# A change to a kernel

A Trainium2 kernel in raw Bass. Each change is traced through the code before it is run; then its result is given, and at the end why.

## The inputs

From the reference program:

~~~python
D_MODEL = 2048
BATCH = 1
SEQ = 256
DEPTH = 1
HEAD_DIM = 128
ATTN_WIDTH = 3 * D_MODEL // 4
N_ATTN_HEADS = ATTN_WIDTH // HEAD_DIM
ATTN_GROUPS = ((128, 1), (512, 4), (2048, 16))
N_GROUPS = len(ATTN_GROUPS)
HEADS_PER_GROUP = N_ATTN_HEADS // N_GROUPS
ATTN_OUT_WIDTH = HEADS_PER_GROUP * HEAD_DIM
BAND = 128
ROPE_THETA = 10000.0
POOL_WIDTH = D_MODEL // 4
POOL_WINDOWS = (2, 4, 8, 16)
POOL_GROUP = POOL_WIDTH // len(POOL_WINDOWS)
IN_WIDTH = 3 * ATTN_WIDTH + POOL_WIDTH + 2 * D_MODEL
PEER_HEADS = 8
PEER_QUERY_DIM = 256
PEER_HALF = PEER_QUERY_DIM // 2
PEER_N_KEYS = 128
PEER_N_EXPERTS = PEER_N_KEYS * PEER_N_KEYS
PEER_TOPK = 16
PEER_CHUNK = 128
EPS = 1e-6
CTX_LEN = 256
GRID_W = 64
DA_HEADS = 8
DA_HALF = HEAD_DIM // 2
MLA_HEADS = 8
MLA_NOPE = 128
MLA_ROPE = 64
MLA_V = 128
Q_RANK = 384
KV_RANK = 256
ROPE_DIM = 64
ROPE_BASE = 10000.0
D_FF = 5632
CONV_W = 3
N_MOD = 6
Q_BLOCK = 128
DA_WIDTH = DA_HEADS * HEAD_DIM
MLA_WIDTH = MLA_HEADS * MLA_V
def setup_inputs(seed=0):
    out = dict(first_inputs(seed))
    for name, value in second_inputs(seed + 1).items():
        if name != "x":
            out[name + "_2"] = value
    return out
def setup_inputs(seed=0):
    import zlib
    import numpy as np
    out = dict(_drawn_inputs(seed))
    spreads = {}
    factors = {'ada_b': 3.513,
     'norm1_g': 8.0,
     'pool_scale': 3.372,
     'norm2_g': 6.858,
     'final_g': 2.877,
     'norm1_w_2': 7.817,
     'q_norm_w_2': 8.0,
     'kv_norm_w_2': 8.0,
     'w_uq_2': 3.122,
     'lambda_q1_2': 4.538,
     'lambda_q2_2': 8.0,
     'lambda_k2_2': 8.0,
     'subln_w_2': 17.28,
     'norm2_w_2': 3.768,
     'conv_b_2': 8.0}
    for name, (base, spread) in spreads.items():
        noise = np.random.default_rng([zlib.crc32(name.encode()), seed]).standard_normal(out[name].shape)
        drawn = base * np.exp(spread * noise) if base else spread * noise
        out[name] = jnp.asarray(drawn.astype(out[name].dtype))
    for name, factor in factors.items():
        out[name] = (out[name] * factor).astype(out[name].dtype)
    return out
~~~

## The kernel

This version passes the check below. Parts that the changes do not touch are left out, as marked.

~~~python
from contextlib import ExitStack
import numpy as np
import concourse.bass as bass
from concourse import mybir
ALU = mybir.AluOpType
ACT = mybir.ActivationFunctionType
AX = mybir.AxisListType.X
F32 = mybir.dt.float32
F32R = mybir.dt.float32r
U32 = mybir.dt.uint32
BF16 = mybir.dt.bfloat16
P = 128
T = 256
D = 2048
KC = D // P
EPS = 1e-6
# ... lines 17 to 29 left out
NG = 8
TURNS = NG - 1
# ... lines 32 to 35 left out
TA = CTX + T
# ... lines 37 to 41 left out
RING = 4
# ... lines 43 to 47 left out
WIDE_QK = 16
ROWS_AHEAD = 2
GATE_ROWS = (7, 7, 5, 7, 6, 6, 6, 6)
ROW_SLOT = [r % 2 for r in range(14)] + [j % 4 for j in range(26)] + [(3, 0, 1)[j % 3] for j in range(12)] + \
    [j % 2 for j in range(12)]
ROW_TURN = [ROW_SLOT[:r].count(ROW_SLOT[r]) for r in range(64)]
TWO_SLOTS = ROW_SLOT.count(0)
# ... lines 55 to 68 left out
OUTS = {}
# ... lines 70 to 73 left out
    OUTS[_name] = _t
# ... lines 75 to 88 left out
for _name, _n in (("mask0", 3 * P), ("mask1", 3 * T), ("cos1", T), ("sin1", T), ("perm1", P),
                  ("ident", P), ("cos2", T), ("sin2", T), ("perm2", P), ("iota", P), ("rcount", 4 * T), ("ones", P)):
# ... lines 91 to 100 left out
    _t += _n
N_VEC = _t
NORMS = (("a1", KC, T, D, True), ("kv", 2, TA, 2 * P, False), ("q", 3, T, 3 * P, False))
NORM_AT = {n[0]: i for i, n in enumerate(NORMS)}
# ... lines 105 to 111 stand in the diff
X_BY_DVE = (3, 7, 11, 15)
X_OF_ACT = {"b1": 0, "a2": 12, "ctx": 24, "b2": 40}
X_OF_DVE = {"b1": 0, "a2": 4, "b2": 8}
def before(name, what):
# ... lines 116 to 121 left out
class Chain:
    def __init__(self, eng, sem):
        self.eng, self.sem, self.n, self.turn = eng, sem, 0, None
# ... lines 125 to 139 left out
    def leave(self, turns):
        base, _, per = self.turn
        assert self.n == per, (self.n, per)
        self.n, self.turn = base + per * turns, None
def build_program(nc, A, out):
    with ExitStack() as ctx:
        def sb(name, shape, dt=F32):
            return ctx.enter_context(nc.sbuf_tensor(name, shape, dt))
        def sem(name):
            return ctx.enter_context(nc.semaphore(name))
# ... lines 150 to 159 left out
        rs = sb("rs", [P, TA])
# ... lines 161 to 163 left out
        cb = sb("cb", [P, 2, D])
# ... lines 165 to 170 left out
        ps = ctx.enter_context(nc.psum_tensor("ps", [P, 8, 512], F32))
        gates_dram = nc.dram_tensor("gates_scratch", (NG, P, NBLK, 16 * BLK), F32, kind="Internal").ap()
        def room(kb, *shape, dt=F32):
            n = int(np.prod(shape))
            at = int(kb * 256)
            assert at + n <= 105 * 256, (kb, shape)
            v = arena[:, at:at + n]
            if dt is not F32:
                v = v.bitcast(dt)
            if len(shape) == 2:
                return v.rearrange("p (a b) -> p a b", a=shape[0])
            if len(shape) == 3:
                return v.rearrange("p (a b c) -> p a b c", a=shape[0], b=shape[1])
            return v
        def cst(name):
            return const[:, CONST[name][0]:CONST[name][1]]
# ... lines 187 to 225 left out
        junk_wo = room(72, D)
# ... lines 227 to 241 left out
        G = room(64, NBLK, 16 * BLK)
        WP = split_room("w_parts", 80 + APART, DEEP, PB * P)
        junk = ps[:, 4:8, :].rearrange("p a b -> p (a b)")
# ... lines 245 to 251 stand in the diff
        q2 = room(0, H2, T)
        k2 = room(8, H2, TA)
        v2 = room(24, 4, H2 * P)
# ... lines 255 to 258 left out
        spare2 = cb[:, 1, 64:]
# ... lines 260 to 264 left out
        mix = cb[:, :, :].rearrange("p a (b c) -> p (a b) c", c=T)
# ... lines 266 to 300 left out
        acc_full = sem("acc_full")
# ... lines 302 to 310 left out
        ctx_in = sem("ctx_in")
# ... lines 312 to 339 left out
        sq_ready = sem("sq_ready")
        sum_ready = sem("sum_ready")
        mean_ready = sem("mean_ready")
        root_ready = sem("root_ready")
# ... lines 344 to 349 stand in the diff
        score_ready = sem("score_ready")
        score_copied = sem("score_copied")
        topf_ready = sem("topf_ready")
        ids_spread = sem("ids_spread")
# ... lines 354 to 389 left out
        def _(sp):
            def load(slot, src, made, n=D):
                if made is not None:
                    sp.wait_ge(acc_full, made)
                sp.dma_start(ring[:, slot % RING, 0:n], src).then_inc(w_slot[slot % RING], 16)
            sp.dma_start(cb[:, 0, :], A["c"]).then_inc(c_in, 16)
            def rows(k):
                for j in range(2):
                    r = 2 * k + j
                    if r >= 4:
                        sp.wait_ge(a0_used, r - 3)
                    sp.dma_start(ada0[r % 4], A["ada"][16 * j + k]).then_inc(a0_slot[r % 4], 16)
            rows(0)
            sp.dma_start(hT[:], A["x"]).then_inc(x_in, 16)
            sp.dma_start(cst("ones"), A["const"][:, CONST["ones"][0]:]).then_inc(const_in, 16)
            sp.dma_start(vec[:], A["vec"]).then_inc(const_in, 16)
            rows(1)
            for k in range(KC):
# ... lines 408 to 418 stand in the diff
                for t in range(16):
                    if name == "wo" and t < RING:
                        load(t, src[t], OUTS["branch"] + 4 * (t + RING + 1))
                    else:
                        load(t, src[t], OUTS[name] + t + 1 - RING)
            for name, src in (("ahead", A["peer_down"]), ("first", A["peer_up"])):
                for t in range(16):
                    load(t, src[t], OUTS[name] + t + 1 - RING)
            first = OUTS["peer"] + 1 - RING
            with sp.Fori(0, TURNS) as i:
                for u in range(32):
                    src = A["peer_down"] if u < 16 else A["peer_up"]
                    load(u, src[i * 16 + (16 + u % 16)], i * 32 + (first + u))
            first = OUTS["q2"] + 1 - RING
            with sp.Fori(0, 3) as i:
# ... lines 434 to 451 left out
            with sp.Fori(0, KC - 1) as i:
                for u in range(RING):
                    if u < 3:
                        sp.wait_ge(piece_used, i * 11 + (PIECES - 1 + USED["down"] + 3 * u + 3))
                    load(u, A["w_down_2"][i * 4 + (4 + u)], None if u < 3 else i + (OUTS["down"] + 1), 11 * P)
            for b in range(4):
                sp.wait_ge(final_ready, KC + 4 * (b + 1))
                sp.dma_start(out[:, 4 * b:4 * b + 4, :], hT[:, 4 * b:4 * b + 4, :]).then_inc(out_done, 16)
            sp.wait_ge(out_done, 64)
        @block.gpsimd
        def _(pool_e):
            def ada_load(tile, slot, src):
                pool_e.wait_ge(a_free, tile + 1)
                pool_e.dma_start(ada[:, slot, :], src).then_inc(a_slot[slot], 16)
            pool_e.wait_ge(a0_used, 32)
            for r in range(64):
                if row_free(r) is not None:
                    pool_e.wait_ge(a_free, row_free(r))
                elif ROW_SLOT[r] >= 2:
                    pool_e.wait_ge(acc_full, OUTS["gate"])
                pool_e.dma_start(row_room[ROW_SLOT[r]], A["ada"][32 + r]).then_inc(a_slot[ROW_SLOT[r]], 16)
            pool_e.wait_ge(a_free, TWO + 64)
            pool_e.wait_ge(acc_full, OUTS["branch"])
            pool_e.dma_start(cb[:, 0, :], A["c_2"]).then_inc(c2_in, 16)
            pool_e.dma_start(cb[:, 1, :], A["c_ctx_2"]).then_inc(c2_in, 16)
            for u in range(12):
                ada_load(64 + u, u % 2, A["ada"][96 + u])
            pool_e.wait_ge(acc_full, OUTS["wq"])
            pool_e.dma_start(keys, A["keys"]).then_inc(keys_in, 16)
            for n in range(NBLK):
                pool_e.wait_ge(g_copied, OHB + OHB * (n + 1))
                pool_e.dma_start(G0[n // 8][:, n % 8, :], stage[n % 2][:, 0:16, :].rearrange("p c t -> p (c t)"))\
                    .then_inc(g0_in[n % 2], 16)
                pool_e.dma_start(gates_dram[1:, :, n, :].rearrange("g p f -> p g f"),
                                 stage[n % 2][:, 16:, :].rearrange("p (g c) t -> p g (c t)", g=TURNS))\
                    .then_inc(g_stored[n % 2], 16)
            pool_e.wait_ge(at_ready, 16 + TWO)
            for j in range(2):
                pool_e.wait_ge(g_stored[j], 16 * NBLK // 2)
            pool_e.dma_start(cb[:, 0, :], A["c_2"]).then_inc(c2_in, 16)
            pool_e.dma_start(cb[:, 1, :], A["c_ctx_2"]).then_inc(c2_in, 16)
            pool_e.dma_start(G, gates_dram[1]).then_inc(g_in, 16)
            def turn_loads(i, last=False):
                for u in range(12):
                    ada_load(i * 12 + (76 + u), u % 2, A["ada"][i * 12 + (108 + u)])
                    if u == 7 and not last:
                        pool_e.wait_ge(at_ready, i * 16 + (32 + TWO))
                        pool_e.dma_start(G, gates_dram[i + 2]).then_inc(g_in, 16)
            with pool_e.Fori(0, TURNS - 1) as i:
                turn_loads(i)
            turn_loads(TURNS - 1, last=True)
            pool_e.wait_ge(acc_full, OUTS["peer"] + 32 * (TURNS - 1) + 16)
            pool_e.dma_start(ctxT, A["ctx"]).then_inc(ctx_in, 16)
        @block.scalar
        def _(act):
            ch = Chain(act, act_done)
            def act_fn(*a, **k):
                return nc.scalar.activation(*a, **k)
            def norm(name, src, sqd, dst, shift=None, cols=T, high_to=None, also_high=None):
                i, n = NORM_AT[name], NORMS[NORM_AT[name]][1]
                for b in range(max(1, n // 4)):
                    w = min(4, n)
                    act_fn(sqd[:, 4 * b:4 * b + w, :], src[:, 4 * b:4 * b + w, :], ACT.Square).then_inc(squared, 1)
                act.wait_ge(var_ready, i + 1)
                act_fn(rs[:, 0:cols], rs[:, 0:cols], ACT.Sqrt).then_inc(std_ready, 1)
# ... lines 517 to 526 left out
            def square(dst, src, **k):
                act_fn(dst, src, ACT.Square, **k).then_inc(sq_ready, 1)
            def root(name, **k):
                act.wait_ge(mean_ready, RUN[name] + 1)
                act_fn(rs[:, 0:T], rs[:, 0:T], ACT.Sqrt, **k).then_inc(root_ready, 1)
# ... lines 532 to 547 left out
            def high(parts, stage_name, i, per, u, slot, n=PIECES * PB, pieces=PIECES, fresh=False):
                for j in range(pieces):
# ... lines 550 to 555 left out
                    else:
                        act.wait_ge(acc_full, full)
# ... lines 558 to 563 left out
            act_fn(cb[:, 0, :], cb[:, 0, :], ACT.Silu).then_inc(c_silu, 1)
            act.wait_ge(x_in, 16)
            for b in range(4):
                act_fn(X[:, 4 * b:4 * b + 4, :], hT[:, 4 * b:4 * b + 4, :], ACT.Square).then_inc(squared, 1)
            act.wait_ge(var_ready, 1)
            act_fn(rs[:, 0:T], rs[:, 0:T], ACT.Sqrt).then_inc(std_ready, 1)
# ... lines 570 to 582 left out
            def bank_out(b):
                act.wait_ge(acc_full, WIDE_QK)
# ... lines 585 to 594 left out
            for u in range(WIDE_QK, 24):
                tile_in("qk", 0, 0, u + 2)
                high(W1, "qk", 0, 0, u + 2, (u + 2) % RING)
                act.wait_ge(acc_full, u + 1)
                act_fn(qk[:, u, :], ps[:, u % BANKS, 0:T], ACT.Copy).then_inc(acc_free, 1)
            def v_out(m):
                o = OUTS["v"] + 2 * m + 1
                act.wait_ge(acc_full, o + 1)
# ... lines 603 to 612 left out
            for k in range(36):
                o = OUTS["gate"] + k + (4 if k > MIX_AFTER else 0)
                act.wait_ge(acc_full, o + 1)
# ... lines 616 to 624 left out
                if k == MIX_AFTER:
                    for g in range(4):
                        o = OUTS["gate"] + MIX_AFTER + 1 + g
                        act.wait_ge(acc_full, o + 1)
# ... lines 629 to 653 left out
            act_fn(cb[:, 0, :], cb[:, 0, :], ACT.Silu).then_inc(c_silu, 1)
            act_fn(cb[:, 1, :], cb[:, 1, :], ACT.Silu).then_inc(c_silu, 1)
# ... lines 656 to 680 left out
            for n in range(16):
# ... lines 682 to 685 left out
                act.wait_ge(acc_full, o + 1)
# ... lines 687 to 690 left out
            def hold(n):
                o = OUTS["ahead"] + n
                act.wait_ge(acc_full, o + 1)
# ... lines 694 to 755 left out
            for u in range(1, 17):
# ... lines 757 to 759 left out
                else:
                    tile_in("peer", 0, 32, u - 15)
                    high(WP, "peer", 0, 32, u - 15, u - 15)
                if u == 6:
                    act.wait_ge(c2_in, 64)
                    act_fn(cb[:, 0, :], cb[:, 0, :], ACT.Silu).then_inc(c_silu, 1)
                    act_fn(cb[:, 1, :], cb[:, 1, :], ACT.Silu).then_inc(c_silu, 1)
            def gelu(i, u):
# ... lines 768 to 773 stand in the diff
                        tile_in("peer", i, 32, u + 1)
                        high(WP, "peer", i, 32, u + 1, (u + 1) % RING)
                    if u <= 16:
# ... lines 777 to 782 stand in the diff
                        high(W2, "q2", 0, 0, u - 30, u - 30, fresh=True)
            def squares_of(c):
                act.wait_ge(acc_free, BANKS + OUTS["peer"] + 32 * (TURNS - 1) + 16 + c + 1)
                square(sq_h[:, c, :], hT[:, c, :])
                square(sq_g[:, c, :], hT[:, c, :], scale=vc("final_g")[:, c:c + 1])
            with act.Fori(0, TURNS - 1) as i:
                peer_turn(i)
            peer_turn(TURNS - 1, last=True)
            root_table()
            squares_of(KC - 1)
# ... lines 793 to 801 stand in the diff
                if len(to.shape) == 3:
                    src = src.rearrange("p (a b) -> p a b", a=to.shape[1])
                return act_fn(to, src, ACT.Copy)
            def root_of(name, cols):
                act.wait_ge(var_ready, NORM_AT[name] + 1)
                act_fn(rs[:, 0:cols], rs[:, 0:cols], ACT.Sqrt).then_inc(std_ready, 1)
            for n in range(31):
# ... lines 809 to 814 left out
                if n == 2:
                    root("ctx")
# ... lines 817 to 832 left out
                elif u % 2:
                    act.wait_ge(acc_full, OUTS[name] + u + 1)
# ... lines 835 to 837 left out
                if n == 15:
                    act.wait_ge(acc_free, BANKS + OUTS["c2"] + 6)
                    act_fn(sq_kv, ckv, ACT.Square).then_inc(squared, 1)
                    act_fn(sq_q, cq, ACT.Square).then_inc(squared, 1)
# ... lines 842 to 872 left out
            for s in range(32 + 1):
# ... lines 874 to 879 left out
                if s in (17, 18):
                    four = slice(4 * (s - 17), 4 * (s - 17) + 4)
                    act.wait_ge(o_copied, 8 + 16)
                    act_fn(sq8[:, four, :], mix[:, four, :], ACT.Square).then_inc(sub_sq, 1)
# ... lines 884 to 908 left out
            def gate_row(i, p):
                act.wait_ge(acc_full, i * U + (OUTS["up"] + 2 * p + 1))
# ... lines 911 to 950 left out
        def _(pe):
            mm = nc.tensor.matmul
            ones, ident = cst("ones"), cst("ident")
# ... lines 954 to 986 left out
            def split_tile(name, i, per, u, to, parts, high, low, slot=None):
                for j in range(PIECES):
# ... lines 989 to 991 left out
                    ins.then_inc(piece_used if j < PIECES - 1 else acc_full, 1)
            def split_pair(name, i, per, parts, to, high, low, x_low, halves=1):
                for j in range(PIECES):
# ... lines 995 to 999 left out
                    for half in range(halves):
                        pe.wait_ge(xl_ready, x_low + halves * j + half + 1)
                        for t in range(2):
                            for b in range(n * half, n * half + n):
                                k = PB * j + b
                                w_high = parts[:, PIECES * t + j, b * P:(b + 1) * P]
                                mm(to[t], w_high, high(k), start=(k == 0), stop=False)
                                mm(to[t], w_high, low(k), start=False, stop=False)
                                ins = mm(to[t], ring_low[:, t, k * P:(k + 1) * P], high(k), start=False,
                                         stop=(k == KC - 1))
                            if half == halves - 1:
                                if j == PIECES - 1:
                                    ins.then_inc(acc_full, 1)
# ... lines 1013 to 1015 left out
                                    ins.then_inc(piece_used, PIECES - 1)
            def sum_squares(name, c, ready, sqd, b=4, last=False):
                pe.wait_ge(sq_ready, SQUARES[name] + ready)
# ... lines 1019 to 1024 stand in the diff
            def split_summed(name, parts, high, low, run, first=0):
                for u in range(first, 16):
                    bank(OUTS[name] + u)
                    split_tile(name, 0, 0, u, ps[:, (OUTS[name] + u) % BANKS, 0:T], parts,
                               lambda k: high[:, k, :], lambda k: low[:, k, :])
                    if u >= 2 and run not in SUMS_ADDED:
                        sum_squares(run, u - 2, u - 1, sq1)
                if run in SUMS_ADDED:
                    sum_added(run, sq1)
                for c in range(ADDED, KC):
                    sum_squares(run, c, c + 1, sq1, last=(c == KC - 1))
            def split_values(name, i, per, m, bank_of, parts, high, low, tbs, turn=0):
                for t in range(2):
                    u = 2 * m + t
                    for j in range(PIECES):
# ... lines 1040 to 1052 left out
                        ins.then_inc(piece_used if j < PIECES - 1 else acc_full, 1)
# ... lines 1054 to 1056 left out
            for k in range(KC):
                pe.wait_ge(x1_ready, k + 1)
                for j in range(PIECES):
# ... lines 1060 to 1068 left out
                    ins.then_inc(piece_used if j < PIECES - 1 else acc_full, 1)
            for u in range(WIDE_QK, 24):
                pe.wait_ge(acc_free, BANKS + 2 * (u - WIDE_QK + 1) if u < WIDE_QK + BANKS else u + 1)
# ... lines 1072 to 1117 left out
            for k in range(36):
                o = OUTS["gate"] + k + (4 if k > MIX_AFTER else 0)
                one(TILES["gate"] + k, o,
                    lambda s, b: blocks(ps[:, b, 0:T], s, KC, lambda c: X[:, c, :]).then_inc(acc_full, 1))
                if k == MIX_AFTER:
                    pe.wait_ge(pooled, 1)
                    for g in range(4):
                        o = OUTS["gate"] + MIX_AFTER + 1 + g
                        bank(o)
                        mm(ps[:, o % BANKS, 0:T], mixw[:, g, :], pads[2][:, g, PAD:], start=True, stop=True)\
                            .then_inc(acc_full, 1)
# ... lines 1129 to 1138 left out
            for t in range(8):
                src = attn if t % 2 == 0 else pool
                pe.wait_ge(w_slot[t % RING], 16 * ((TILES["branch"] + t) // RING + 1))
                for n in range(4):
                    o = OUTS["branch"] + 4 * t + n
                    bank(o)
                    blocks(ps[:, o % BANKS, 0:T], t, 4, lambda c: src[:, c, :], at=4 * n).then_inc(acc_full, 1)
            split_pair("wo", 0, 0, WO, [ps[:, (OUTS["wo"] + t) % BANKS, 0:T] for t in range(2)],
                       lambda k: GH[:, k, :], lambda k: GL[:, k, :], 4)
            split_summed("wo", WO, GH, GL, "b1", 2)
            def keys_of(h):
# ... lines 1150 to 1152 left out
                for tb in range(2):
                    for j in range(2):
                        c = 2 * h + j
                        ins = mm(ps[:, 4 + h % 2, (2 * tb + j) * P:(2 * tb + j + 1) * P],
# ... lines 1157 to 1162 stand in the diff
                o = OUTS["wq"] + n
                bank(o)
                split_tile("wq", 0, 0, n, ps[:, o % BANKS, 0:T], WP, lambda k: XH[:, k, :], lambda k: XL[:, k, :])
# ... lines 1166 to 1175 left out
            def ahead(u, ks=range(KC)):
# ... lines 1177 to 1183 left out
                if ks[-1] == KC - 1:
                    ins.then_inc(acc_full, 1)
# ... lines 1186 to 1202 left out
            for u in range(16):
                bank(OUTS["first"] + u)
                for j in range(PIECES):
# ... lines 1206 to 1210 left out
                    ins.then_inc(piece_used if j < PIECES - 1 else acc_full, 1)
            def expert_tile(i, u):
                pe.wait_ge(acc_free, i * 32 + (OUTS["peer"] + u + 1))
                xh, xl = (XH, XL) if u < 16 else (ATH, ATL)
                for j in range(PIECES):
                    if u == 16:
                        pe.wait_ge(at_ready, i * 16 + (16 + PB * (j + 1) + TWO))
                    ins = piece(ps[:, u % BANKS, 0:T], WP, (PIECES * u + j) % DEEP,
                                i * (32 * PIECES) + (16 + SPLIT["peer"] + PIECES * u + j + 1),
                                u % RING, PB * j, PB * j, PB, lambda k: xh[:, k, :], lambda k: xl[:, k, :], KC)
                    ins.then_inc(piece_used if j < PIECES - 1 else acc_full, 1)
            def sum_both(c):
                sum_squares("a2", c, 2 * c + 2, sq_h)
                sum_squares("a2", c, 2 * c + 2, sq_g, b=5, last=(c == KC - 1))
            for i in range(TURNS - 1):
                for u in range(32):
                    expert_tile(i, u)
            for u in range(32):
                expert_tile(TURNS - 1, u)
            sum_added("a2", sq_h)
# ... lines 1231 to 1240 stand in the diff
            pe.wait_ge(xl_ready, X_LOW["ctx"] + 4)
            for n in range(6):
                o, lo = OUTS["c2"] + n, 0 if n < 3 else CTX
# ... lines 1244 to 1254 left out
            def turn_rope(n):
# ... lines 1256 to 1258 left out
                mm(ps[:, 4 + n % 2, 0:w], cst("perm2"), src, start=True, stop=True).then_inc(rotated, 1)
# ... lines 1260 to 1270 left out
            for t in range(4):
                tile = TILES["uq"] + t
                pe.wait_ge(w_slot[tile % RING], 16 * (tile // RING + 1))
                for n in range(4):
                    o = OUTS["uq"] + 4 * t + n
                    bank(o)
                    blocks(ps[:, o % BANKS, 0:T], tile, 3, lambda k: cq[:, k, :], at=3 * n).then_inc(acc_full, 1)
# ... lines 1278 to 1283 left out
            for t in range(2):
                tile = TILES["ukv"] + t
                pe.wait_ge(w_slot[tile % RING], 16 * (tile // RING + 1))
                for n in range(8):
# ... lines 1288 to 1293 left out
                    ins.then_inc(acc_full, 1)
# ... lines 1295 to 1330 left out
            for s in range(32 + 1):
# ... lines 1332 to 1337 left out
                if s in (19, 21):
# ... lines 1339 to 1341 left out
                        pe.wait_ge(sub_var, b)
                    for j in range(2):
                        ins = mm(ps[:, 1 + 2 * j, :], ones, sq8[:, 4 * b + 2 * j:4 * b + 2 * j + 2, :],
                                 start=True, stop=True)
# ... lines 1346 to 1351 stand in the diff
                for u in range(first, U):
                    pe.wait_ge(acc_free, i * U + (OUTS["up"] + 2 * (u // 2) + 2))
                    for j in range(PIECES):
                        ins = piece(ps[:, (OUTS["up"] + u) % BANKS, 0:T], WF, (PIECES * u + j) % DEEP,
                                    i * (U * PIECES) + (16 + SPLIT["up"] + PIECES * u + j + 1),
                                    u % RING, PB * j, PB * j, PB, lambda k: XH[:, k, :], lambda k: XL[:, k, :], KC)
                        ins.then_inc(piece_used if j < PIECES - 1 else acc_full, 1)
            up_tiles(0, 2)
            with pe.Fori(1, FF // 4) as i:
                up_tiles(i, 0)
            pe.wait_ge(hid_done, 1)
            def down_tiles(i, last=False):
                for n in range(4):
                    pe.wait_ge(acc_free, i * 4 + (OUTS["down"] + n + 1))
                    for p in range(12):
# ... lines 1367 to 1371 left out
                        ins.then_inc(piece_used if p < 11 else acc_full, 1)
# ... lines 1373 to 1380 left out
        def _(dve):
            ch = Chain(dve, dve_done)
            vv = nc.vector
            def ada_static(tile, to):
# ... lines 1385 to 1387 left out
                vv.tensor_tensor_reduce(at, at, cb[:, 0, :], 1.0, 0.0, ALU.mult, ALU.add, to).then_inc(a_free, 1)
            def norm(name, src, dst, gain, shift_cols=None, cols=T, b=4):
                i = NORM_AT[name]
                _, n, _, width, _ = NORMS[i]
                dve.wait_ge(summed, i + 1)
                vv.tensor_scalar(rs[:, 0:cols], ps[:, b, 0:cols], 1.0 / width, EPS, ALU.mult, ALU.add)\
                    .then_inc(var_ready, 1)
                dve.wait_ge(std_ready, i + 1)
                ch.link(vv.reciprocal(rs[:, 0:cols], rs[:, 0:cols]))
                for k in range(n):
                    vv.scalar_tensor_tensor(dst[:, k, :], src[:, k, :], gain[:, k:k + 1], rs[:, 0:cols],
                                            ALU.mult, ALU.mult).then_inc(scaled, 1)
# ... lines 1400 to 1408 stand in the diff
            def add_squares(name, c, ready, *squares):
                dve.wait_ge(sq_ready, SQUARES[name] + ready)
                for sqd in squares:
                    ins = vv.tensor_tensor(sqd[:, 0, :], sqd[:, 0, :], sqd[:, c, :], ALU.add)
# ... lines 1413 to 1418 left out
            def unit(src, z, b, n=4):
                some = slice(n * b, n * b + n)
                vv.tensor_tensor(z[:, some, :], src[:, some, :], rs[:, 0:T].unsqueeze(1).broadcast_to([P, n, T]),
# ... lines 1422 to 1427 left out
            def split_unit(name, src, z, x, xh, xl, gain, shift):
                for m in range(KC // 2 + 2):
                    if m < KC // 2:
                        unit(src, z, m, 2)
                        k = 2 * m + 1
                        if k in X_BY_DVE:
                            dve.wait_ge(unit_ready, UNITS[name] + m + 1)
                            vv.tensor_scalar(x[:, k, :], z[:, k, :], gain[:, k:k + 1], shift[:, k:k + 1], ALU.mult,
                                             ALU.add).then_inc(x_of_dve, 1)
# ... lines 1437 to 1467 left out
            vv.tensor_scalar(rs[:, 0:T], ps[:, 4, 0:T], 1.0 / D, EPS, ALU.mult, ALU.add).then_inc(var_ready, 1)
            dve.wait_ge(std_ready, 1)
            ch.link(vv.reciprocal(rs[:, 0:T], rs[:, 0:T]))
            def scale_x(b):
                vv.tensor_tensor(X[:, 4 * b:4 * b + 4, :], hT[:, 4 * b:4 * b + 4, :],
                                 rs[:, 0:T].unsqueeze(1).broadcast_to([P, 4, T]), ALU.mult).then_inc(scaled_x, 1)
# ... lines 1474 to 1490 left out
            def rope(step, rot_n, bankn, chunk, w, a, b, cos, sin):
# ... lines 1492 to 1494 left out
                vv.tensor_tensor(chunk, a, b, ALU.add).then_inc(roped, 1)
# ... lines 1496 to 1511 left out
            dve.wait_ge(acc_full, OUTS["gate"])
# ... lines 1513 to 1563 left out
            for t in range(8):
# ... lines 1565 to 1567 left out
                for n in range(4):
                    o, c = OUTS["branch"] + 4 * t + n, 4 * (t // 2) + n
                    dve.wait_ge(acc_full, o + 1)
# ... lines 1571 to 1579 left out
            def row_of_next(r, junk, a_wait):
                m = r // 2 if r < 8 else r - 4
                slot = m % 2
                dve.wait_ge(a_slot[slot], a_wait + 16 * (m // 2 + 1))
                if r < 8 and r % 2 == 0:
                    ch.link(vv.tensor_tensor_reduce(junk, ada[:, slot, :], cb[:, 1, :], 1.0, 0.0, ALU.mult,
                                                    ALU.add, modt[:, 12 + m:13 + m]))
                else:
                    vv.tensor_tensor_reduce(ada[:, slot, :], ada[:, slot, :], cb[:, 0, :], 1.0, 0.0,
                                            ALU.mult, ALU.add, modt[:, m:m + 1]).then_inc(a_free, 1)
# ... lines 1590 to 1594 left out
            for n in range(17):
                if n:
                    low(WO if n < 15 else WP, SPLIT["wo"] + PIECES * (n + 1) + 1, n + 1, (n + 1) % RING)
                    c, o = n - 1, OUTS["wo"] + n - 1
                    dve.wait_ge(acc_full, o + 1)
                    vv.scalar_tensor_tensor(hT[:, c, :], ps[:, o % BANKS, 0:T], mod1[:, 32 + c:33 + c], hT[:, c, :],
# ... lines 1601 to 1607 stand in the diff
            split_unit("b1", hT, sq1, XF, XH, XL, coef, mod1[:, 48:64])
            keep_rows(TWO + 64 + 12, slice(0, 4), slice(32, 40))
            def best(to_v, to_i, rows, n):
                for r in range(n):
# ... lines 1612 to 1716 left out
            for u in range(1, 17):
# ... lines 1718 to 1722 left out
                dve.wait_ge(acc_full, o + 1)
                vv.scalar_tensor_tensor(hT[:, c, :], ps[:, o % BANKS, 0:T], mod1[:, 80 + c:81 + c], hT[:, c, :],
                                        ALU.mult, ALU.add).then_inc(acc_free, 1)
            dve.wait_ge(acc_free, BANKS + OUTS["peer"])
# ... lines 1727 to 1737 left out
            def expert_out(i, u):
                dve.wait_ge(acc_full, i * 32 + (OUTS["peer"] + 16 + u + 1))
                vv.scalar_tensor_tensor(hT[:, u, :], ps[:, u % BANKS, 0:T], mod1[:, 80 + u:81 + u], hT[:, u, :],
                                        ALU.mult, ALU.add).then_inc(acc_free, 1)
            def peer_turn(i, last=False):
                for u in range(1, 33):
# ... lines 1744 to 1747 left out
                    if last and u >= 31:
# ... lines 1749 to 1753 left out
                    if last and u > 16:
                        rows = {17: 8, 18: 9, 20: 10, 21: 11, 23: 12, 24: 13, 26: 14, 27: 15}
                        r = rows[u] if u in rows else None
                    else:
                        r = u // 2 if u % 2 else None
                    if r is not None:
# ... lines 1760 to 1765 stand in the diff
                        keep_rows_of(i)
                        ch.link(vv.tensor_tensor(mod2[:], mod2[:], vc("b_ada_2"), ALU.add))
                        ch.link(vv.tensor_tensor(modc[:], modc[:], vc("b_ada_2")[:, 0:32], ALU.add))
                        gain_of(mod2[:, 16:32], vc("norm1_w_2"))
# ... lines 1770 to 1775 stand in the diff
                ch.enter(i, 39)
                peer_turn(i)
            ch.leave(TURNS - 1)
            peer_turn(TURNS - 1, last=True)
            dve.wait_ge(sum_ready, RUN["a2"] + 1)
            ch.link(vv.tensor_scalar(rs[:, T:2 * T], ps[:, 4, 0:T], 1.0 / D, EPS, ALU.mult, ALU.add))
            vv.scalar_tensor_tensor(rs[:, 0:T], rs[:, T:2 * T], EPS * D, ps[:, 5, 0:T], ALU.mult, ALU.add)\
                .then_inc(mean_ready, 1)
            invert("a2")
            split_unit("a2", hT, sq_h, X2[:, :, CTX:], X2H[:, :, CTX:], X2L[:, :, CTX:], coef_f, mod2[:, 0:KC])
# ... lines 1786 to 1789 left out
                     both("cos2", m), both("sin2", m))
            def to_next(c):
                vv.scalar_tensor_tensor(hT[:, c, :], hT[:, c, :], vc("final_g")[:, c:c + 1], rs[:, T:2 * T],
                                        ALU.mult, ALU.mult).then_inc(final_ready, 1)
# ... lines 1794 to 1800 stand in the diff
                        unit(ctxT, ctxT, b)
                if n in (5, 6):
                    for b in range(2 * (n - 5), 2 * (n - 5) + 2):
                        x_low("ctx", X2[:, :, 0:CTX], X2H[:, :, 0:CTX], X2L[:, :, 0:CTX], b)
                if n == 8:
                    dve.wait_ge(root_first, 1)
                    ch.link(vv.reciprocal(rs[:, T:2 * T], rs[:, T:2 * T]))
# ... lines 1808 to 1841 left out
            def prob2(u):
# ... lines 1843 to 1847 left out
                if two == 2:
# ... lines 1849 to 1851 left out
                    vv.scalar_tensor_tensor(w[:, 0, :], w[:, 0, :], small[:, s0:s0 + 1], w[:, 1, :],
                                            ALU.mult, ALU.add).then_inc(p_ready, 1)
# ... lines 1854 to 1867 left out
            for s in range(32):
# ... lines 1869 to 1871 left out
                if s in (20, 22):
# ... lines 1873 to 1876 left out
                    vv.tensor_scalar(rs8[:, 4 * b + 2:4 * b + 4, :].rearrange("p a b -> p (a b)"), ps[:, 3, :],
                                     1.0 / P, EPS, ALU.mult, ALU.add).then_inc(sub_var, 1)
# ... lines 1879 to 1896 left out
            for n in range(1, 17):
                low(WO2 if n < 15 else WF, SPLIT["wo2"] + PIECES * (n + 1) + 1, n + 1, (n + 1) % RING)
                c, o = n - 1, OUTS["wo2"] + n - 1
                dve.wait_ge(acc_full, o + 1)
                vv.scalar_tensor_tensor(hT[:, c, :], ps[:, o % BANKS, 0:T], mod2[:, 32 + c:33 + c], hT[:, c, :],
                                        ALU.mult, ALU.add).then_inc(acc_free, 1)
# ... lines 1903 to 1921 left out
            def hidden(i, p):
# ... lines 1923 to 1925 left out
                dve.wait_ge(acc_full, i * U + (o + 1))
# ... lines 1927 to 1944 left out
            def down_out(i, n):
                dve.wait_ge(acc_full, i * 4 + (OUTS["down"] + n + 1))
                c = i * 4 + n
                vv.scalar_tensor_tensor(hT[:, c, :], ps[:, (OUTS["down"] + n) % BANKS, 0:T],
                                        mod2[:, bass.ds(i * 4 + 80 + n, 1)] if not isinstance(i, int) else
                                        mod2[:, 4 * i + 80 + n:4 * i + 81 + n], hT[:, c, :],
                                        ALU.mult, ALU.add).then_inc(acc_free, 1)
# ... lines 1952 to 2015 left out
def kernel(**inputs):
# ... lines 2017 to 2053 left out
        "w_in": np.concatenate([w1[:, :2048].reshape(KC, P, 16 * P), tiled(w1[:, 2048:3072]), tiled_values(w1[:, 3072:4608]), tiled(w1[:, 4608:])], axis=0),
# ... lines 2055 to 2070 left out
    A = {k: nc.dram_tensor(f"in_{k}", v.shape, F32, kind="ExternalInput").ap() for k, v in arrays.items()}
# ... lines 2072 to 2075 left out
~~~

## The check

Each version is built for the chip and then run in the instruction-level simulator with its race detector on. The run must end, and the outputs must be finite and agree with the reference within bounds. A version can fail by a data race, a semaphore race, a deadlock, NaN or inf, wrong values, a read of memory that it has not written, or a refusal by the build. The simulator fills memory that was never written with NaN and refuses most reads of bytes that still belong to an earlier tile.

## Change 1, to the kernel above

~~~diff
--- before.py
+++ after.py
@@ -105,7 +105,7 @@
 ADDED = KC - 2
 SUMS_ADDED = {"a2": 2, "b2": 3, "f2": 4}
 RUN = {"b1": 0, "a2": 1, "ctx": 2, "b2": 3, "f2": 4}
-SQUARES = {"b1": 0, "a2": KC, "ctx": 3 * KC, "b2": 3 * KC + 4, "f2": 4 * KC + 4}
+SQUARES = {"b1": 0, "a2": KC, "b2": 3 * KC, "f2": 4 * KC}
 X_LOW = {"b1": 8, "a2": 16, "ctx": 24, "b2": 32}
 X_HIGH = {"b1": 8, "a2": 16, "ctx": 24, "b2": 28}
 UNITS = {"b1": 0, "a2": 8, "ctx": 16, "b2": 20}
@@ -245,7 +245,7 @@
         gl = room(99.5, 2, T)
         sq_h, sq_g = room(0, KC, T), room(64, KC, T)
         ctxT = room(16, KC, T)
-        sq_ctx = room(32, KC, T)
+        sq_ctx = [cb[:, 1, 16:16 + 4 * T].rearrange("p (a b) -> p a b", a=4), room(101, 4, T)]
         X2 = nc.alloc_sbuf_tensor_at("x2", [P, KC, TA], F32, offset=arena_at + 81 * 1024)[:]
         X2L, X2H = split_room("x2_low", 81, KC, TA), split_room("x2_high", 49, KC, TA)
         W2 = split_room("w_parts_2", 113 + APART, DEEP, PB * P)
@@ -344,6 +344,8 @@
         root_first = sem("root_first")
         unit_ready = sem("unit_ready")
         squares_added = sem("squares_added")
+        ctx_squared = sem("ctx_squared")
+        ctx_added = sem("ctx_added")
         x_ready = sem("x_ready")
         x_of_dve = sem("x_of_dve")
         final_ready = sem("final_ready")
@@ -408,11 +410,17 @@
                 load(k, A["w_in"][k], None if k < RING else k + 1 - RING)
                 if k + 2 < KC:
                     rows(k + 2)
+            def more(u, i):
+                load(u, A["w_in"][i * RING + (WIDE_QK + u)], i * RING + (WIDE_QK + u + 1 - RING))
+            more(0, 0)
+            more(1, 0)
             sp.dma_start(const[:, 0:CONST["ones"][0]], A["const"][:, 0:CONST["ones"][0]]).then_inc(tables_in, 16)
             sp.dma_start(mixw, A["pool_mix"]).then_inc(tables_in, 16)
-            with sp.Fori(0, (72 - WIDE_QK) // RING) as i:
+            more(2, 0)
+            more(3, 0)
+            with sp.Fori(1, (72 - WIDE_QK) // RING) as i:
                 for u in range(RING):
-                    load(u, A["w_in"][i * RING + (WIDE_QK + u)], i * RING + (WIDE_QK + u + 1 - RING))
+                    more(u, i)
             for t in range(8):
                 load(t, A["w_branch"][t], 72 - RING + t + 1 if t < RING else OUTS["branch"] + 4 * (t - RING + 1))
             for name, src in (("wo", A["w_out"]), ("wq", A["peer_wq"])):
@@ -768,6 +776,12 @@
                 act.wait_ge(acc_full, i * 32 + (OUTS["peer"] + u + 1))
                 act.wait_ge(at_ready, i * 16 + (16 + u + TWO - 1))
                 act_fn(gl[:, u % 2, :], ps[:, u % BANKS, 0:T], ACT.Gelu).then_inc(gelu_done, 1)
+            def square_ctx(b):
+                if b == 0:
+                    act.wait_ge(ctx_in, 16)
+                if b >= 2:
+                    act.wait_ge(ctx_added, b - 1)
+                act_fn(sq_ctx[min(b, 1)], ctxT[:, 4 * b:4 * b + 4, :], ACT.Square).then_inc(ctx_squared, 1)
             def peer_turn(i, last=False):
                 for u in range(1, 33):
                     if u + 1 < 32 or not last:
@@ -777,6 +791,8 @@
                         gelu(i, u - 1)
                     if last and u >= 18:
                         squares_of(u - 18)
+                    if last and u in (20, 21, 24, 27):
+                        square_ctx((20, 21, 24, 27).index(u))
                     if last and u in (30, 31):
                         tile_in("in2", 0, 0, u - 30)
                         act.wait_ge(a_free, TWO + 64 + 96)
@@ -793,9 +809,6 @@
             root("a2", scale=1.0 / D)
             act_fn(rs[:, T:2 * T], rs[:, T:2 * T], ACT.Sqrt).then_inc(root_first, 1)
             shift_high_pairs("a2", sq_h, X2[:, :, CTX:], X2H[:, :, CTX:], coef_f, mod2[:, 0:KC])
-            act.wait_ge(ctx_in, 16)
-            for b in range(4):
-                square(sq_ctx[:, 4 * b:4 * b + 4, :], ctxT[:, 4 * b:4 * b + 4, :])
             def out_copy(o, to, n=T):
                 act.wait_ge(acc_full, o + 1)
                 src = ps[:, o % BANKS, 0:n]
@@ -1019,6 +1032,9 @@
                 ins = mm(ps[:, b, 0:T], ones, sqd[:, c, :], start=(c == 0), stop=(c == KC - 1))
                 if last:
                     ins.then_inc(sum_ready, 1)
+            def keep_clock(n, b):
+                for _ in range(n):
+                    mm(ps[:, b, :], ones, cst("rcount")[:, 0:512], start=True, stop=True)
             def sum_added(name, sqd, b=4):
                 pe.wait_ge(squares_added, SUMS_ADDED[name])
                 mm(ps[:, b, 0:T], ones, sqd[:, 0, :], start=True, stop=False)
@@ -1157,6 +1173,7 @@
                                  pq[:, c, tb * P:(tb + 1) * P], keys[:, c, :], start=True, stop=True)
                 ins.then_inc(score_ready, 1)
             pe.wait_ge(keys_in, 16)
+            keep_clock(6, 6)
             split_pair("wq", 0, 0, WP, [ps[:, (OUTS["wq"] + t) % BANKS, 0:T] for t in range(2)],
                        lambda k: XH[:, k, :], lambda k: XL[:, k, :], X_LOW["b1"], 2)
             for n in range(2, 16):
@@ -1231,10 +1248,13 @@
             sum_added("a2", sq_g, 5)
             for c in range(ADDED, KC):
                 sum_both(c)
+            pe.wait_ge(ctx_added, 3)
+            for c in range(4):
+                ins = mm(ps[:, 6, 0:T], ones, sq_ctx[0][:, c, :], start=(c == 0), stop=(c == 3))
+            ins.then_inc(sum_ready, 1)
+            keep_clock(4, 7)
             x_high, x_low = (lambda k: X2H[:, k, CTX:]), (lambda k: X2L[:, k, CTX:])
             split_pair("q2", 0, 0, W2, [ps[:, t, 0:T] for t in range(2)], x_high, x_low, X_LOW["a2"], 2)
-            for c in range(KC):
-                sum_squares("ctx", c, c // 4 + 1, sq_ctx, last=(c == KC - 1))
             for u in range(2, 8):
                 bank(OUTS["q2"] + u)
                 split_tile("q2", 0, 0, u, ps[:, u % BANKS, 0:T], W2, x_high, x_low)
@@ -1346,6 +1366,7 @@
                     ins.then_inc(sub_sum, 1)
             pe.wait_ge(xl_ready, X_LOW["ctx"] + 4 + 4)
             split_summed("wo2", WO2, MH, ML, "b2")
+            keep_clock(6, 6)
             split_pair("up", 0, 0, WF, [ps[:, (OUTS["up"] + t) % BANKS, 0:T] for t in range(2)],
                        lambda k: XH[:, k, :], lambda k: XL[:, k, :], X_LOW["b2"], 2)
             def up_tiles(i, first):
@@ -1400,9 +1421,9 @@
                 dve.wait_ge(scaled, before(name, "scaled") + n)
             def gain_of(scale, g):
                 ch.link(vv.scalar_tensor_tensor(coef[:], scale, 1.0, g, ALU.add, ALU.mult))
-            def mean(name):
+            def mean(name, b=4):
                 dve.wait_ge(sum_ready, RUN[name] + 1)
-                vv.tensor_scalar(rs[:, 0:T], ps[:, 4, 0:T], 1.0 / D, EPS, ALU.mult, ALU.add).then_inc(mean_ready, 1)
+                vv.tensor_scalar(rs[:, 0:T], ps[:, b, 0:T], 1.0 / D, EPS, ALU.mult, ALU.add).then_inc(mean_ready, 1)
             def invert(name):
                 dve.wait_ge(root_ready, RUN[name] + 1)
                 ch.link(vv.reciprocal(rs[:, 0:T], rs[:, 0:T]))
@@ -1601,7 +1622,8 @@
                                             ALU.mult, ALU.add).then_inc(acc_free, 1)
                     if n == 1:
                         dve.wait_ge(c_silu, 3)
-                    row_of_next(n - 1, junk_wo, 16 * TWO_SLOTS)
+                    for r in ([n - 1] if n < 8 else [7, 8] if n == 8 else [n] if n < 16 else []):
+                        row_of_next(r, junk_wo, 16 * TWO_SLOTS)
             dve.wait_ge(acc_free, BANKS + OUTS["wq"])
             mean("b1")
             invert("b1")
@@ -1760,6 +1782,8 @@
                         row_of_next(r, junk, i * 96 + 16 * (TWO_SLOTS + 6))
                     if last and 20 <= u < 19 + ADDED:
                         add_squares("a2", u - 19, 2 * (u - 18), sq_h, sq_g)
+                    if last and u in (22, 25, 28):
+                        add_ctx((22, 25, 28).index(u))
                     if u == 32 and not last:
                         keep_rows_of(i)
                     if u == 28 and last:
@@ -1770,6 +1794,11 @@
                         ch.link(vv.tensor_tensor(coef_f, coef[:], vc("final_g"), ALU.mult))
                         gain_of(modc[:, 16:32], vc("norm1_w_2"))
                 dve.wait_ge(acc_free, i * 32 + (BANKS + OUTS["peer"] + 32))
+            def add_ctx(b):
+                dve.wait_ge(ctx_squared, b + 2)
+                if b:
+                    dve.wait_ge(ctx_added, b)
+                vv.tensor_tensor(sq_ctx[0], sq_ctx[0], sq_ctx[1], ALU.add).then_inc(ctx_added, 1)
             def keep_rows_of(i):
                 keep_rows(i * 12 + (TWO + 76 + 12), bass.ds(i * 4 + 4, 4), bass.ds(i * 8 + 40, 8))
             with dve.Fori(0, TURNS - 1) as i:
@@ -1794,7 +1823,7 @@
             for n in range(2, 30):
                 low(W2, SPLIT["q2"] + PIECES * n + 1, n, n % RING)
                 if n == 2:
-                    mean("ctx")
+                    mean("ctx", 6)
                 if n == 3:
                     invert("ctx")
                     for b in range(4):
~~~

### Trace

1. The hunks, in order.
- `SQUARES`: loses "ctx"; "b2" moves to 3*KC, "f2" to 4*KC.
- `sq_ctx`: was `room(32, KC, T)`; now two 4 KiB pieces, `cb[:, 1, 16:1040]` and `room(101, 4, T)`.
- New semaphores `ctx_squared` and `ctx_added`.
- SP: `w_in` tiles 16 to 19 are issued around the table loads; the Fori starts at 1.
- ACT: `square_ctx(b)` at u = 20, 21, 24, 27 of the last `peer_turn`; the old four squares after `shift_high_pairs` go, with their `ctx_in` wait.
- PE: `keep_clock` before "wq" (bank 6), "q2" (bank 7), "up" (bank 6); the ctx sum becomes four matmuls into bank 6 before "q2".
- DVE: `mean` gets a bank; `row_of_next` in the wo loop is regrouped; `add_ctx` runs at u = 22, 25, 28 of the last turn; `mean("ctx", 6)`.

2. `SQUARES`. Old: a2 = 16, ctx = 48, b2 = 52, f2 = 68. The four ctx squares incremented `sq_ready` through `square`. They now increment `ctx_squared`, so later thresholds must fall by 4: b2 = 48, f2 = 64. Consistent.

3. SP order. `more(u, i)` has the formula of the removed `load`. `more(0..3, 0)` plus Fori from 1 to 14 covers the same 56 tiles in the same order. `more(0,0)` waits for `acc_full` 13 and `more(1,0)` for 14, so the table loads now sit behind those waits. Does a QK tile up to 14 need `tables_in`? The lines on its waiters are left out; the printed QK matmuls for k < 16 show only the `x1_ready` wait. No fault is shown.

4. New space. `room(101, 4, T)` is at word 25856 and ends at 26880 = 105*256, which `room` admits. `gl = room(99.5, 2, T)` ends at 101.5, so half of `gl[:, 1, :]` is shared. Is gl still read at u = 21? The last gelu is at u = 16. ACT's `squares_of(3)` precedes `square_ctx(1)` and waits for the `acc_free` of `expert_out(3)`. That waits for an `acc_full` whose PE tile came after `pe.wait_ge(at_ready, ...)` for all 16 rows. The products that read gl are done. Closed. `X2` also covers these bytes, from offset 81 KiB, but is written after `unit_ready`, which follows `add_ctx(2)` on DVE. Whether WP at `80 + APART` reaches 101 cannot be formed, since APART is left out.

5. `cb[:, 1, 16:1040]`. Who still reads it? `row_of_next` reads `cb[:, 1, :]` only for even r below 8; in the last turn the last is r = 6, at u = 13. ACT at u = 20 has passed `squares_of(2)`, hence `expert_out(2)`, later on DVE. Closed. What stands in words 0 to 63 of that row is in left-out lines.

6. The chain of squares and adds. `square_ctx(0)` writes piece 0, b = 1, 2, 3 write piece 1. `add_ctx(b)` waits for `ctx_squared` b+2; `square_ctx(2)` waits for `ctx_added` 1, `square_ctx(3)` for 2. PE waits for 3. Among themselves these increments have no cycle: 20, 21, add at 22, 24, add at 25, 27, add at 28.

7. `ctx_in` against its new position. Question: can the DMA of `ctxT` have been issued when ACT is at u = 20 of the last turn? Its only source is the last line of the Pool queue:
`turn_loads(TURNS - 1, last=True)`, then `pool_e.wait_ge(acc_full, OUTS["peer"] + 32 * (TURNS - 1) + 16)`, then `dma_start(ctxT, ...)`. No hunk touches Pool. So all twelve `ada_load` waits of the last turn come first.

8. Those waits. With i = 6 the tiles are 148 + m, m = 0 to 11, each behind `a_free >= tile + 1`, that is 149 + m. The total after all rows is `TWO + 64 + 96`, so tile t consumed makes `a_free` = TWO + t + 1. Only two slots are used, `u % 2`: tile m overwrites tile m-2. The wait protects exactly that reuse when TWO = 2. The defining line of TWO is left out, but a larger value would let the load overwrite an unread row, and 0 would make a load wait for its own consumer. So m = 11 (a_free >= 160) cannot be issued before row m = 9 has been consumed, or m = 10 if TWO is 1, which is later still.

9. When DVE consumes m = 9. `m = r // 2 if r < 8 else r - 4`, so m = 9 is r = 13. In the last turn `rows = {17: 8, 18: 9, 20: 10, 21: 11, 23: 12, 24: 13, 26: 14, 27: 15}`: r = 13 is at u = 24. Therefore `ctx_in` reaches 16 only after DVE has passed u = 24's row.

10. Can DVE reach u = 24 while ACT stands at u = 20? DVE runs `add_squares("a2", u - 19, 2 * (u - 18), sq_h, sq_g)` for 20 <= u < 33 (ADDED = 14).
- u = 20: needs SQUARES + 4, that is `squares_of(0)` and `(1)`. ACT did these at its u = 18 and 19.
- u = 21: needs + 6, `squares_of(2)`, at ACT's u = 20. In the ACT body `squares_of(u - 18)` precedes `square_ctx`, so this is issued.
- u = 22: needs + 8, `squares_of(3)`, which ACT issues at u = 21.
But ACT's u = 20 ends with `square_ctx(0)`, which begins `act.wait_ge(ctx_in, 16)`.

11. The state then, with TWO = 2. DVE has consumed rows through r = 11 (m = 7, tile 155): `a_free` = 158. Pool has issued m = 9 (tile 157 needs 158) and stands at m = 10, which needs 159. That needs r = 12 at DVE's u = 23. DVE stands at u = 22, for `sq_ready`. ACT stands at `ctx_in`. The cycle is ACT to Pool to DVE to ACT. Each queue is in order (the Trainium skill gives ACT and DVE as strict FIFO, and says semaphore waits for a DMA happen on the issuing sequencer), so none can step past.

12. Is there another increment? `ctx_in` has no other DMA, `a_free` has no later producer than `row_of_next` here, and `sq_ready` for a2 comes only from `squares_of`. Before the change the `ctx_in` wait stood after all of ACT's last turn, so DVE reached u = 27 and Pool was released. The new place removes that. The cycle does not depend on timing.

13. Remaining places. The wo loop: rows 0 to 6 at n = 1 to 7, 7 and 8 at n = 8, 9 to 15 at n = 9 to 15: sixteen rows, once each. `keep_clock` reads 512 columns of `rcount` (4*T = 1024), one bank per matmul, start and stop set; legal. Bank 7 was last written as `junk` at u = 13 of the last turn. Bank 6 for ctx is read by `mean("ctx", 6)` after `sum_ready`, in the order of `RUN` (a2 = 1, ctx = 2). No other fault is shown.

14. Weighing. Space, counts and the new add chain close. The early wait of `square_ctx(0)` forms a closed cycle on every schedule, in the last peer turn. The forecast is that the run stops there with ACT waiting on `ctx_in`, Pool on `a_free` and DVE on `sq_ready`.

Verdict before the run: it deadlocks (chance of passing: 4 in 100).

### Result

The version deadlocked.

~~~text
DeadlockException: Deadlock detected!
simulate(): machine quiescent with 50 timeline(s) still parked — deadlock:
  core 0 I-1234: parked on SemWait { wait: SyncWait { sync_type: semaphore, id: 110, ant_name: Some("a_free"), wait_mode: sem_ge_imm, wait_value: Some(158), wait_reg: None }, receive_overhead_ns: 8 }
  core 0 I-23190: parked on SemWait { wait: SyncWait { sync_type: semaphore, id: 196, ant_name: Some("lo_ready"), wait_mode: sem_ge_imm, wait_value: Some(1209), wait_reg: None }, receive_overhead_ns: 29 }
~~~

## Trying a fix

Steps 7 to 12 found the cycle. The `a_free` 158 is Pool at m = 9, one load before step 11's m = 10; DVE likely stalls earlier, in a left-out line. The `lo_ready` 1209 waiter is not printed. The `ctx_in` load must leave Pool before that wait.

~~~diff
--- before.py
+++ after.py
@@ -506,9 +506,10 @@
                         pool_e.wait_ge(at_ready, i * 16 + (32 + TWO))
                         pool_e.dma_start(G, gates_dram[i + 2]).then_inc(g_in, 16)
+                    if u == 8 and last:
+                        pool_e.wait_ge(acc_full, OUTS["peer"] + 32 * (TURNS - 1) + 16)
+                        pool_e.dma_start(ctxT, A["ctx"]).then_inc(ctx_in, 16)
             with pool_e.Fori(0, TURNS - 1) as i:
                 turn_loads(i)
             turn_loads(TURNS - 1, last=True)
-            pool_e.wait_ge(acc_full, OUTS["peer"] + 32 * (TURNS - 1) + 16)
-            pool_e.dma_start(ctxT, A["ctx"]).then_inc(ctx_in, 16)
         @block.scalar
         def _(act):
~~~

The failing run passed `a_free` 157, so Pool reaches the new place after m = 8, and the kept `acc_full` wait is for expert tiles before ACT's u = 20. ACT then continues and releases DVE and the last three rows. The risk is that left-out users of `ctxT`'s bytes, or of the two new `sq_ctx` pieces, relied on later waits. That seems unlikely, since the load keeps its own guard. Chance of passing: 80 in 100.

The patched version passed the check.

The pass confirms that Pool reaches the new place and that the cycle is gone; the patched version was not run on a chip. It cures the fault: all loads and the `acc_full` guard stay. The last three row loads now queue behind the `ctxT` load, which no longer follows the `a_free` waits 158 to 160. "DVE likely stalls earlier, in a left-out line" rests on lines not shown. `keep_clock` and the new pieces were not tested alone.

## Why change 1 failed

The deciding rule follows from the order of the queues in the code: a wait cannot be met by an increment queued behind work that needs what the waiter does after that wait. Before the change the `ctx_in` wait followed ACT's whole last turn, so the rows drained first. The Trainium skill gives in-order ACT and DVE queues, with the DMA's wait on the issuing sequencer, so a chip would hang as well (not run).

The trace in hindsight. The forecast of a deadlock was right, and steps 7 to 11 found the cycle ACT, Pool, DVE.

Step 11 is false in its final state: "Pool has issued m = 9 (tile 157 needs 158) and stands at m = 10, which needs 159". The message parks Pool one load earlier, so `a_free` was at most 157, not "158". With TWO = 2 that means rows through r = 10 (m = 6, tile 154), and "DVE stands at u = 22" is then wrong too: it had not finished the row of u = 21. The same goes for step 14's "DVE on `sq_ready`": the row of u = 21 stands ahead of the `add_squares` of u = 21, and the four squares that u = 20 needs were issued at ACT's u = 18 and 19.

Step 10 weighed only the squares and left out DVE's low parts, whose lines in the turn are not printed; they are the likely place of the earlier stall. TWO = 2 rests on a left-out line. The pass of the patched version settles that the remaining hunks, taken together, meet the check.

To carry over. When a wait is moved earlier on one engine, find the queue that issues its increment and list every wait ahead of that increment; any of them that needs the moved waiter's later work closes a cycle.
